# A change to a kernel

A Trainium2 kernel in Tile. Each change is traced through the code before it is run; then its result is given, and at the end why.

## The inputs

From the reference program:

~~~python
D_MODEL = 1024
BATCH = 1
SEQ = 512
DEPTH = 4
CTX_LEN = 256
GRID_W = 64
N_MIXERS = 3
N_CONV_LAYERS = (DEPTH + 2) // N_MIXERS
N_RWKV_LAYERS = (DEPTH + 1) // N_MIXERS
N_ATTN_LAYERS = DEPTH // N_MIXERS
CONV_WIDTH = 31
RWKV_HEAD = 64
RWKV_HEADS = D_MODEL // RWKV_HEAD
DECAY_LORA = 64
ICLR_LORA = 64
ATTN_HEAD = 128
ATTN_Q_HEADS = D_MODEL // 64
ATTN_KV_HEADS = ATTN_Q_HEADS // 2
ATTN_GROUP = ATTN_Q_HEADS // ATTN_KV_HEADS
ATTN_QW = ATTN_Q_HEADS * ATTN_HEAD
ATTN_KVW = ATTN_KV_HEADS * ATTN_HEAD
Q_BLOCK = 128
ROPE_THETA = 10000.0
AXIS_DIM = ATTN_HEAD // 2
NORM_EPS = 1e-6
LN_EPS = 1e-5
GN_EPS = 64e-5
kernel_name = "hybrid_conv_rwkv7_gqa_prefix_dit"
~~~

The reference program's inputs, by name, type and shape:

~~~text
x: float32 [1, 512, 1024]
c: float32 [1, 1024]
ctx: float32 [1, 256, 1024]
c_ctx: float32 [1024]
norm_g: float32 [4, 1024]
mod_w: float32 [4, 1024, 3072]
mod_b: float32 [4, 3072]
conv_w_in: float32 [2, 1024, 3072]
conv_dw: float32 [2, 31, 1024]
conv_db: float32 [2, 1024]
conv_ln_g: float32 [2, 1024]
conv_ln_b: float32 [2, 1024]
conv_w_out: float32 [2, 1024, 1024]
rwkv_mu: float32 [1, 6, 1024]
rwkv_w_r: float32 [1, 1024, 1024]
rwkv_w_k: float32 [1, 1024, 1024]
rwkv_w_v: float32 [1, 1024, 1024]
rwkv_w_g: float32 [1, 1024, 1024]
rwkv_w0: float32 [1, 2, 1024]
rwkv_w1: float32 [1, 2, 1024, 64]
rwkv_w2: float32 [1, 2, 64, 1024]
rwkv_a0: float32 [1, 2, 1024]
rwkv_a1: float32 [1, 2, 1024, 64]
rwkv_a2: float32 [1, 2, 64, 1024]
rwkv_k_k: float32 [1, 1024]
rwkv_k_a: float32 [1, 1024]
rwkv_r_k: float32 [1, 16, 64]
rwkv_ln_g: float32 [1, 1024]
rwkv_ln_b: float32 [1, 1024]
rwkv_w_o: float32 [1, 1024, 1024]
attn_w_in: float32 [1, 1024, 6144]
attn_q_g: float32 [1, 128]
attn_k_g: float32 [1, 128]
attn_w_out: float32 [1, 2048, 1024]
final_g: float32 [1024]
~~~

## The kernel

This version passes the check below. Parts that the changes do not touch are left out, as marked.

~~~python
from contextlib import ExitStack
import numpy as np
import concourse.bass as bass
import concourse.tile as tile
from concourse import mybir
F32 = mybir.dt.float32
F32R = mybir.dt.float32r
AF = mybir.ActivationFunctionType
ALU = mybir.AluOpType
AX = mybir.AxisListType
PSUM = bass.MemoryType.PSUM
DRAM = bass.MemoryType.DRAM
D = 1024
P = 128
NT = D // P
CTX = 256
SEQ = 512
TOK = CTX + SEQ
CW = 31
PAD = CW // 2
DEPTH = 4
C_ID, C_ONE, C_BLK, C_TRI, C_MASK, C_END = 0, 128, 256, 384, 512, 640
def shape_constants():
# ... lines 24 to 30 left out
    c[:, C_MASK:C_MASK + P] = np.tile(m, (2, 1))
# ... lines 32 to 41 left out
class Trunk:
    def __init__(self, tc, I, out, upto=DEPTH, dumps=None):
        self.tc, self.nc, self.I, self.out = tc, tc.nc, I, out
        self.upto, self.dumps = upto, dumps or {}
    marks = None
    def mark(self, label):
        if self.marks is not None:
            self.marks.append((int(self.nc.get_next_instruction_name()[2:]), label))
    def vec(self, name, n=1):
        b = self.vbase[name]
        return self.VT[:, b:b + NT * n]
    def load_vectors(self, ctx):
        nc, tc, I = self.nc, self.tc, self.I
        rows = []
        def add(name, ap, n):
            rows.append((name, ap, n * NT))
# ... lines 58 to 74 left out
        self.VT = self.cp.tile([P, nt * P], F32, name="VT")
        self.vbase = {}
        with tc.tile_pool(name="vr", bufs=1) as vp, tc.tile_pool(name="vps", bufs=2, space=PSUM) as vps:
            VR = vp.tile([P, nt, P], F32, name="VR")
# ... lines 79 to 89 left out
            for t in range(nt):
                ps = vps.tile([P, P], F32, name="vps")
                nc.tensor.transpose(ps, VR[:, t, :], self.ident)
                nc.vector.tensor_copy(self.VT[:, t * P:(t + 1) * P], ps)
    def wload(self, src, kt, cols, lo_eng):
        nc = self.nc
        n = kt * cols
        raw = self.wp.tile([P, 1024], F32, tag="wraw", name="wraw")
        nc.sync.dma_start(raw[:, :n].rearrange("p (k c) -> p k c", c=cols),
                          src.rearrange("(k p) c -> p k c", p=P))
        hi = self.wp.tile([P, 1024], F32R, tag="whi", name="whi")
        nc.scalar.activation(hi[:, :n], raw[:, :n], AF.Copy)
        lo = self.wp.tile([P, 1024], F32R, tag="wlo", name="wlo")
        lo_eng.tensor_tensor(out=lo[:, :n], in0=raw[:, :n], in1=hi.bitcast(F32)[:, :n], op=ALU.subtract)
        return (hi[:, :n].rearrange("p (k c) -> p k c", c=cols),
                lo[:, :n].rearrange("p (k c) -> p k c", c=cols))
    def mm3(self, segs, w, x, kt, m0=0, m=P, k0=0, first=True, last=True):
        nc = self.nc
        (wh, wl), (xh, xl) = w, x
        for k in range(kt):
            for i, (a, b) in enumerate(((wh, xh), (wh, xl), (wl, xh))):
                for ps, ts in segs:
                    nc.tensor.matmul(ps, a[:, k, m0:m0 + m], b[k0 + k][:, ts],
                                     start=first and k == 0 and i == 0,
                                     stop=last and k == kt - 1 and i == 2)
    def modulation(self, i):
# ... lines 116 to 118 left out
        for n in range(6):
            ps = self.ps_s.tile([P, 512], F32, tag="sm", name="mps")
            for h in range(2):
                raw = self.mp.tile([P, 4, 512], F32, tag="mraw", name="mraw")
# ... lines 123 to 128 left out
            row = self.mp.tile([2, 512], F32, tag="mrow", name="mrow")
            nc.vector.tensor_copy(row, ps[0:2, :])
            pt = self.ps_s.tile([P, 512], F32, tag="sm", name="mpt")
# ... lines 132 to 142 left out
    def shift_c(self, i, m, s):
        return self.modT[i][:, m, s:s + 1]
    def gate_c(self, i, m, s):
        return self.modT[i][:, 16 + m, s:s + 1]
    def stat_begin(self, lat_only=False):
        self.stat_ps = self.ps_b.tile([P, 1024], F32, tag="big", name="stat")
        self.stat_segs = [(0, CTX, SEQ)] if lat_only else [(0, CTX, SEQ), (512, 0, CTX)]
    def stat_add(self, m):
        nc = self.nc
        sq = self.tp.tile([P, TOK], F32, tag="sq", name="sq")
        for o, t0, n in self.stat_segs:
            nc.scalar.activation(sq[:, t0:t0 + n], self.xs(m, o // 512), AF.Square)
            nc.tensor.matmul(self.stat_ps[:, o:o + n], self.mean_m, sq[:, t0:t0 + n],
                             start=(m == 0), stop=(m == NT - 1))
    def stat_end(self):
        nc = self.nc
        self.rpool = ExitStack()
        rp = self.rpool.enter_context(self.tc.tile_pool(name="rp", bufs=1, side="right"))
        self.R = R = rp.tile([P, TOK], F32, tag="R", name="R", bufs=1)
        for o, t0, n in self.stat_segs:
            nc.scalar.activation(R[:, t0:t0 + n], self.stat_ps[:, o:o + n], AF.Sqrt, bias=self.eps_n)
            nc.vector.reciprocal(R[:, t0:t0 + n], R[:, t0:t0 + n])
    def segs_of(self, lat_only):
        return [(0, CTX, SEQ)] if lat_only else [(0, CTX, SEQ), (1, 0, CTX)]
    def normed(self, i, R, lat_only):
        nc = self.nc
        out = []
        for m in range(NT):
            hh, hl = self.hhi[:, m, :], self.hlo[:, m, :]
            t = self.tp.tile([P, TOK], F32, tag="t", name="t")
# ... lines 173 to 179 left out
    def conv_layer(self, i, j, lat_only, filler):
        nc, tc, I = self.nc, self.tc, self.I
# ... lines 182 to 195 left out
        with tc.tile_pool(name="cv", bufs=1) as cv, tc.tile_pool(name="cd", bufs=1, space=DRAM) as cd:
            SGD = [cd.tile([P, TOK], F32, name=f"SGD{m}", tag=f"SGD{m}") for m in range(NT)]
            Y = [cv.tile([P, nout], F32, name=f"Y{m}", tag=f"Y{m}") for m in range(NT)]
            hx = self.hx
            for m in range(NT):
                pss = []
                for part in (1, 0, 2):
                    w = self.wload(w_in[:, part * D + m * P: part * D + (m + 1) * P], NT, P, nc.gpsimd)
                    ps = self.ps_b.tile([P, 1024], F32, tag="big", name="cps")
# ... lines 205 to 208 left out
                th = cv.tile([P, 1024], F32, tag="th", name="th")
                nn = 512 + (0 if lat_only else CTX)
                nc.scalar.activation(th[:, :nn], pb[:, :nn], AF.Tanh, scale=0.5)
                yp = cv.tile([P, width], F32, tag="yp", name="yp", bufs=2)
# ... lines 213 to 219 left out
                sg = cv.tile([P, TOK], F32, tag="sg", name="sg", bufs=2)
# ... lines 221 to 227 left out
                a2 = cv.tile([P, nout], F32, tag="a2", name="a2")
                for q in range(npool):
# ... lines 230 to 233 left out
                    else:
                        a3 = cv.tile([P, nout], F32, tag="a3", name="a3")
# ... lines 236 to 245 left out
            pm = self.ps_b.tile([P, 1024], F32, tag="big", name="pm")
            pq = self.ps_b.tile([P, 1024], F32, tag="big", name="pq")
            for m in range(NT):
                sq = self.tp.tile([P, 783], F32, tag="sq", name="sqy")
# ... lines 250 to 258 left out
            mean = cv.tile([P, TOK], F32, tag="a2", name="mean")
            rs = cv.tile([P, TOK], F32, tag="a3", name="rs")
            m2 = self.tp.tile([P, TOK], F32, tag="t", name="m2")
# ... lines 262 to 266 left out
            for m in range(NT):
                z = self.tp.tile([P, TOK], F32, tag="t", name="z")
                sg = cv.tile([P, TOK], F32, tag="sg", name="sg2", bufs=2)
# ... lines 270 to 281 left out
    def out_proj(self, i, w_out, y, segs):
# ... lines 283 to 285 left out
        for m in range(NT):
            w = self.wload(w_out[:, m * P:(m + 1) * P], NT, P, nc.gpsimd)
            ps = self.ps_b.tile([P, 1024], F32, tag="big", name="ops")
# ... lines 289 to 297 left out
    def rwkv_layer(self, i, dr):
        nc, tc, I = self.nc, self.tc, self.I
        keep = lambda n: [dr.tile([P, TOK], F32, name=f"{n}{m}", tag=f"{n}{m}") for m in range(NT)]
        self.dv, self.dbv, self.dg, self.dy = (keep(n) for n in ("dv", "dbv", "dg", "dy"))
        self.dF = [dr.tile([P, 6, TOK], F32, name=f"dF{m}", tag=f"dF{m}") for m in range(NT)]
        self.dvar = dr.tile([2 * NT, TOK], F32, name="dvar", tag="dvar")
# ... lines 304 to 307 left out
        with tc.tile_pool(name="rk", bufs=1) as rk:
            self.T = [rk.tile([P, TOK], F32, name=f"T{d}", tag=f"T{d}") for d in range(2)]
# ... lines 310 to 314 left out
            self.MS = rk.tile([P, 4, NT], F32, name="MS")
# ... lines 316 to 321 left out
            self.KB = rk.tile([P, 2, NT], F32, name="KB")
            nc.vector.tensor_scalar(out=self.KB[:, 0, :], in0=ka, scalar1=-1.0, scalar2=2.0, op0=ALU.mult, op1=ALU.add)
            nc.vector.tensor_scalar(out=self.KB[:, 1, :], in0=ka, scalar1=0.5, scalar2=None, op0=ALU.mult)
            self.a0h = rk.tile([P, 2 * NT], F32, name="a0h")
# ... lines 326 to 336 left out
        with ExitStack() as c3:
            self.open_pools(c3)
            hp = c3.enter_context(tc.tile_pool(name="yp", bufs=1))
            yh = hp.tile([P, NT, TOK], F32R, name="yh")
            yl = hp.tile([P, NT, TOK], F32R, name="yl")
            rs = hp.tile([2 * NT, TOK], F32, name="rs")
# ... lines 343 to 346 left out
            sel = hp.tile([2 * NT, NT, P], F32, name="sel")
            nc.vector.tensor_copy(sel.rearrange("r m (a c) -> r (m a) c", c=64),
                                  self.ident[0:2 * NT, 0:2 * NT].unsqueeze(2).to_broadcast([2 * NT, 2 * NT, 64]))
            for m in range(NT):
                y = self.tp.tile([P, TOK], F32, tag="t", name="yt")
                nc.sync.dma_start(y, self.dy[m])
                g = self.tp.tile([P, 2, TOK], F32, tag="yg", name="yg")
                nc.sync.dma_start(g[:, 0, :], self.dbv[m])
                nc.sync.dma_start(g[:, 1, :], self.dg[m])
                pr = self.ps_b.tile([P, 1024], F32, tag="big", name="pr")
# ... lines 357 to 366 left out
    def rwkv_features(self, i, c1):
        nc, tc, I = self.nc, self.tc, self.I
        hp = c1.enter_context(tc.tile_pool(name="h1", bufs=1))
        self.mark("L1norm")
        W, MB = TOK + 3, 10
        H = [hp.tile([P, W], F32, name=f"H{m}", tag=f"H{m}") for m in range(NT)]
        XX = [hp.tile([P, W - 2], F32, name=f"XX{m}", tag=f"XX{m}") for m in range(NT)]
        segs = [(0, CTX + 1, CTX, SEQ), (1, 0, 0, CTX)]
        for m in range(NT):
# ... lines 376 to 382 left out
            t = self.tp.tile([P, 783], F32, tag="sq", name="nb")
# ... lines 384 to 389 left out
        fp = c1.enter_context(tc.tile_pool(name="f1", bufs=1))
        mu = self.vec("mu", 6)
        class Mix:
            def __init__(mx, n):
                mx.n, mx.h, mx.l = n, [], []
            def step(mx):
# ... lines 396 to 398 left out
                t = self.tp.tile([P, 783], F32, tag="mt", name="mt")
# ... lines 400 to 402 left out
                h = fp.tile([P, W - 2], F32R, tag="mh", name="mh", bufs=MB)
                nc.scalar.activation(h, t, AF.Copy)
                l = fp.tile([P, W - 2], F32R, tag="ml", name="ml", bufs=MB)
# ... lines 406 to 408 left out
            def all(mx):
                for _ in range(NT):
                    mx.step()
                return mx.h, mx.l
        self.mark("L1lora")
        def project(w, x):
            ps = self.ps_b.tile([P, 1024], F32, tag="big", name="pps")
            self.mm3([(ps[:, 0:CTX], slice(0, CTX)), (ps[:, 512:1024], slice(CTX + 1, CTX + 1 + SEQ))], w, x, NT)
            return ps
        psegs = [(0, 0, CTX), (512, CTX, SEQ)]
        def evac(dst, ps, f):
            for o, t0, n in psegs:
                f(dst[:, t0:t0 + n], ps[:, o:o + n], t0, n)
        def lora(x, name):
            wr = self.wp.tile([P, 1024], F32, tag="wraw", name="lraw")
            wv = wr.rearrange("p (k c) -> p k c", c=P)
            for d in range(2):
                nc.sync.dma_start(wv[:, :, 64 * d:64 * d + 64], I[name][0][d].rearrange("(k p) c -> p k c", p=P))
            hi = self.wp.tile([P, 1024], F32R, tag="whi", name="lhi")
            nc.scalar.activation(hi, wr, AF.Copy)
            lo = self.wp.tile([P, 1024], F32R, tag="wlo", name="llo")
            nc.vector.tensor_tensor(out=lo, in0=wr, in1=hi.bitcast(F32), op=ALU.subtract)
            return (hi.rearrange("p (k c) -> p k c", c=P), lo.rearrange("p (k c) -> p k c", c=P)), x
        def wcol(name, m):
            return self.wload(I[name][0][:, m * P:(m + 1) * P], NT, P, nc.vector)
# ... lines 434 to 447 left out
        HA, HB = slice(0, 64), slice(64, 128)
        m1, m4, mk, mv, mr, mg = (Mix(n) for n in (1, 4, 2, 3, 0, 5))
        A2 = fp.tile([P, D], F32, name="A2")
        nc.sync.dma_start(A2, I["rwkv_a2"][0].rearrange("d l c -> (d l) c"))
        AL = fp.tile([P, TOK], F32, name="AL")
# ... lines 453 to 465 left out
        def k_body(m, ps):
            k = self.tp.tile([P, TOK], F32, tag="t", name="k")
            evac(k, ps, lambda d, p, t0, n: nc.scalar.activation(d, p, AF.Copy))
            for n, h in ((1, HA), (0, HB)):
                nc.sync.dma_start(self.dF[m][h, n, :], k[h])
            kp = fp.tile([P, TOK], F32, tag="f0", name="kp", bufs=2)
            nc.gpsimd.tensor_scalar(out=kp, in0=k, scalar1=self.vec("k_k")[:, m:m + 1], scalar2=0.0, op0=ALU.mult, op1=ALU.add)
            sq = self.tp.tile([P, TOK], F32, tag="sq", name="ksq")
            nc.scalar.activation(sq, kp, AF.Square)
            return kp, sq
        def k_post(m, st):
            kp, sq = st
            pn = self.ps_b.tile([P, 1024], F32, tag="big", name="pn")
            rn = fp.tile([P, TOK], F32, tag="f1", name="rn")
            for o, t0, n in psegs:
                nc.tensor.matmul(pn[:, o:o + n], self.blk, sq[:, t0:t0 + n], start=True, stop=True)
                nc.scalar.activation(rn[:, t0:t0 + n], pn[:, o:o + n], AF.Sqrt, bias=self.eps_k)
            nc.vector.reciprocal(rn, rn)
            nc.gpsimd.tensor_tensor(out=kp, in0=kp, in1=rn, op=ALU.mult)
            for n, h in ((0, HA), (1, HB), (2, slice(0, P))):
                nc.sync.dma_start(self.dF[m][h, n, :], kp[h])
        last = phase("L1k", "rwkv_w_k", mk, mv, k_body, k_post, ahead)
        ahead = [wcol("rwkv_w_v", 0), wcol("rwkv_w_v", 1)]
        def v_body(m, ps):
            v = self.tp.tile([P, TOK], F32, tag="t", name="v")
            evac(v, ps, lambda d, p, t0, n: nc.scalar.activation(d, p, AF.Copy))
            nc.sync.dma_start(self.dv[m], v)
            if m == 0:
                last()
        def none(m, st):
            pass
        phase("L1v", "rwkv_w_v", mv, mr, v_body, none, ahead)
        ahead = [wcol("rwkv_w_r", 0), wcol("rwkv_w_r", 1)]
        def r_body(m, ps):
            r = self.tp.tile([P, TOK], F32, tag="t", name="r")
            evac(r, ps, lambda d, p, t0, n: nc.scalar.activation(d, p, AF.Copy))
            nc.sync.dma_start(self.dF[m][:, 3, :], r)
            ta = []
            for d in range(2):
                pa = self.ps_b.tile([P, 1024], F32, tag="big", name="pa")
                w = slice(64 * d, 64 * d + 64)
                t = fp.tile([P, TOK], F32, tag=f"f{d}", name=f"ta{d}", bufs=2 - d)
# ... lines 508 to 513 left out
            k = self.tp.tile([P, TOK], F32, tag="mt2", name="kl")
            for n, h in ((1, HA), (0, HB)):
                nc.sync.dma_start(k[h], self.dF[m][h, n, :])
            q = self.tp.tile([P, TOK], F32, tag="sq", name="q")
            nc.vector.scalar_tensor_tensor(out=q, in0=k, scalar=self.vec("r_k")[:, m:m + 1], in1=r, op0=ALU.mult, op1=ALU.mult)
            u = fp.tile([P, TOK], F32, tag="f2", name="u")
# ... lines 520 to 524 left out
        def r_post(m, q):
            pb = self.ps_b.tile([P, 1024], F32, tag="big", name="pb")
            v = self.tp.tile([P, TOK], F32, tag="mt2", name="vl")
            nc.sync.dma_start(v, self.dv[m])
            bv = fp.tile([P, TOK], F32, tag="f3", name="bv")
            for o, t0, n in psegs:
                nc.tensor.matmul(pb[:, o:o + n], self.blk, q[:, t0:t0 + n], start=True, stop=True)
                nc.vector.tensor_tensor(out=bv[:, t0:t0 + n], in0=pb[:, o:o + n], in1=v[:, t0:t0 + n], op=ALU.mult)
            nc.sync.dma_start(self.dbv[m], bv)
        last2 = phase("L1r", "rwkv_w_r", mr, mg, r_body, r_post, ahead)
        ahead = [wcol("rwkv_w_g", 0), wcol("rwkv_w_g", 1)]
        def g_body(m, ps):
            g = self.tp.tile([P, TOK], F32, tag="t", name="g")
            evac(g, ps, lambda d, p, t0, n: nc.scalar.activation(d, p, AF.Silu))
            nc.sync.dma_start(self.dg[m], g)
            if m == 0:
                last2()
        phase("L1g", "rwkv_w_g", mg, None, g_body, none, ahead)
    def rwkv_scan(self, c2):
        nc, tc = self.nc, self.tc
        C = 64
        HF = 384
        NQ = 6
        EH = -float(np.exp(-0.5))
        tr = c2.enter_context(tc.tile_pool(name="tr", bufs=1))
        sc = c2.enter_context(tc.tile_pool(name="scn", bufs=2))
        ds = c2.enter_context(tc.tile_pool(name="dsc", bufs=2, space=DRAM))
        ps = c2.enter_context(tc.tile_pool(name="pscan", bufs=1, space=PSUM))
        ident = self.ident
        A, B = slice(0, 64), slice(64, 128)
        self.mark("L1scan")
        RW = [sc.tile([P, P], F32, name=f"RW{d}{e}", tag=f"RW{d}{e}", bufs=1) for d in range(2) for e in range(2)]
# ... lines 557 to 560 left out
        ARP = sc.tile([P, NQ, 2 * P], F32, name="ARP", tag="ARP", bufs=1)
        nc.gpsimd.memset(ARP[A, :, P:], 0.0)
        nc.gpsimd.memset(ARP[B, :, 0:P], 0.0)
        V = [sc.tile([P, HF + 2 * C], F32, name=f"V{d}", tag=f"V{d}", bufs=1) for d in range(2)]
        for d in range(2):
            nc.gpsimd.memset(V[d][:, 0:C], 0.0)
            nc.gpsimd.memset(V[d][:, C + HF:], 0.0)
        blk2 = sc.tile([P, 2], F32, name="blk2", tag="blk2", bufs=1)
        nc.vector.tensor_copy(blk2, self.blk64[:, ::C])
        def pieces(h, d):
            if d == 0:
                return [(0, h * HF, HF)]
            return [(0, CTX + HF, HF - CTX), (HF - CTX, 0, CTX)] if h == 0 else [(0, CTX, HF)]
        def sm(name, tag="sm", bufs=2):
            return ps.tile([P, 512], F32, tag=tag, name=name, bufs=bufs)
        def aux(name):
            return sm(name, "aux")
        ch = lambda a: a.rearrange("p (q t) -> p q t", t=C)
        def feats(p, h, d, G):
            F = tr.tile([P, 5, HF], F32, tag="F", name="F")
# ... lines 581 to 592 left out
            for j in range(3):
                nc.tensor.matmul(pz[:, j * P:(j + 1) * P], self.T[d][:, h * HF + j * P:h * HF + (j + 1) * P], Rw,
                                 start=True, stop=True)
            yield
            sg = tr.tile([P, HF], F32, tag="sg", name="sg")
            nc.scalar.activation(sg, pz[:, :HF], AF.Tanh, scale=0.5)
            yield
            nc.vector.tensor_scalar(out=sg, in0=sg, scalar1=0.5, scalar2=0.5, op0=ALU.mult, op1=ALU.add)
# ... lines 601 to 604 left out
            def slot(s):
                M = tr.tile([P, HF], F32, tag="M", name="M")
                nc.gpsimd.tensor_scalar(out=M, in0=F[:, 4, :], scalar1=self.MS[:, 2 * s + 1, p:p + 1],
                                        scalar2=self.MS[:, 2 * s, p:p + 1], op0=ALU.mult, op1=ALU.add)
                nc.gpsimd.tensor_tensor(out=F[:, s, :], in0=F[:, s, :], in1=M, op=ALU.mult)
            slot(0)
            yield
            Dt = tr.tile([P, NQ, C + 1], F32, tag="Dt", name="Dt")
            iD = tr.tile([P, HF], F32, tag="sg", name="iD")
            nc.gpsimd.memset(Dt[:, :, 0:1], 1.0)
            nc.scalar.activation(Dt[:, :, 1:], ch(pc[:, :HF]), AF.Exp, scale=EH)
            slot(1)
            yield
            nc.scalar.activation(iD, pc[:, :HF], AF.Exp, scale=-EH)
            AR = sc.tile([P, NQ, 2, C], F32, tag="AR", name="AR", bufs=10)
            nc.gpsimd.tensor_tensor(out=AR[:, :, 0, :], in0=ch(fv[2]), in1=Dt[:, :, 0:C], op=ALU.mult)
            DC = sc.tile([P, NQ], F32, tag="DC", name="DC", bufs=10)
# ... lines 622 to 627 left out
            BK = tr.tile([P, NQ, 2, C], F32, tag="BK", name="BK")
# ... lines 629 to 632 left out
        def grams(p, h, d, G):
            BK = G["BK", h, d]
            GM = sc.tile([P, NQ, 2 * P], F32, tag="GM", name="GM", bufs=9)
            G["GM", h, d] = GM
            pg = {}
            def gram(u):
                if u % 2 == 0:
                    pg[u] = sm("pg").rearrange("p (e c) -> p e c", c=2 * P)
                nc.tensor.matmul(pg[u - u % 2][:, u % 2, :], BK[:, u].rearrange("p s t -> p (s t)"), ARP[:, u, :], start=True, stop=True)
            def mask(u):
                nc.vector.tensor_tensor(out=GM[:, u:u + 2, :].rearrange("p e (a c) -> p (e a) c", c=P),
                                        in0=pg[u].rearrange("p e (a c) -> p (e a) c", c=P),
                                        in1=self.mask.unsqueeze(1).to_broadcast([P, 4, P]), op=ALU.mult)
# ... lines 646 to 659 left out
            BKT = sc.tile([P, NQ, P], F32, tag="BKT", name="BKT", bufs=9)
            G["BKT", h, d] = BKT
            pt = {}
            def turn(u):
                pt[u] = sm("pt").rearrange("p (e c) -> p e c", c=P)
                for e in range(3):
                    nc.tensor.transpose(pt[u][:, e, :], BK[:, u + e].rearrange("p s t -> p (s t)"), ident)
# ... lines 667 to 673 left out
            yield
            nc.scalar.activation(BKT[:, 0:3, :], pt[0][:, 0:3], AF.Copy)
            turn(3)
            yield
            nc.scalar.activation(BKT[:, 3:6, :], pt[3][:, 0:3], AF.Copy)
            yield
        def values(p, h, G):
            VT = sc.tile([P, 2, NQ, P], F32, tag="VT", name="VT", bufs=3)
            G["VT", h] = VT
            pend = None
            for d in range(2):
                if d == 0:
                    dst = V[d][:, C:C + HF]
                else:
                    Vr = tr.tile([P, HF], F32, tag="Vr", name="Vr")
                    dst = Vr
                for o, t0, w in pieces(h, d):
                    nc.sync.dma_start(dst[:, o:o + w], self.dv[p][:, t0:t0 + w])
            yield
            for d in range(2):
                if d == 1:
                    nc.scalar.activation(V[d][:, C:C + HF], Vr[:, ::-1], AF.Copy)
                for w0, n in ((0, 4), (4, 3)):
                    pt = aux("pv").rearrange("p (e c) -> p e c", c=P)
                    for e in range(n):
                        w = w0 + e
                        nc.tensor.transpose(pt[:, e, :], V[d][:, w * C:(w + 2) * C], ident)
                    yield
                    na = min(n, NQ - w0)
                    nc.vector.tensor_copy(VT[B, d, w0:w0 + na, 0:C], pt[B, 0:na, 0:C])
                    b0 = 1 if w0 == 0 else 0
                    nc.scalar.activation(VT[A, d, w0 + b0 - 1:w0 + n - 1, C:2 * C], pt[A, b0:n, C:2 * C], AF.Copy)
                    yield
        def load_inverse(G):
            G["inst"] = inst = tr.tile([P, 32, 32], F32, tag="inst", name="inst")
            nc.sync.dma_start(inst[0:96], G["gd"].rearrange("a u s t -> (a u) s t"))
        def inverse(p, G):
            inst = G["inst"]
            Ti = tr.tile([P, 32, 32], F32, tag="Ti", name="Ti")
            nc.gpsimd.memset(Ti[0:96], 0.0)
            nc.gpsimd.memset(Ti[0:96].rearrange("p a b -> p (a b)")[:, ::33], 1.0)
            Tt = sc.tile([P, 24, C], F32, tag="Tt", name="Tt")
            G["Tt"] = Tt
            for hb in (1, 3):
                nc.gpsimd.memset(Tt[hb * 32:(hb + 1) * 32, :, 0:32], 0.0)
            yield
            for j in range(31):
                n, c = 31 - j, j + 1
                tm = tr.tile([P, 256], F32, tag="tm", name="tm")
                o = tm[0:96, 0:n * c].rearrange("p (a b) -> p a b", b=c)
                nc.vector.tensor_tensor(out=o, in0=inst[0:96, j, j + 1:32].unsqueeze(2).to_broadcast([96, n, c]),
                                        in1=Ti[0:96, j, 0:c].unsqueeze(1).to_broadcast([96, n, c]), op=ALU.mult)
                yield
                nc.vector.tensor_tensor(out=Ti[0:96, j + 1:32, 0:c], in0=Ti[0:96, j + 1:32, 0:c], in1=o, op=ALU.add)
                yield
            nc.vector.tensor_copy(inst[0:96], Ti[0:96].rearrange("p a b -> p b a"))
            td = ds.tile([4, 24, 32, 32], F32, tag="td", name="td")
            ttd = ds.tile([4, 24, 32, 32], F32, tag="ttd", name="ttd")
            nc.sync.dma_start(td.rearrange("a u s t -> (a u) s t"), Ti[0:96])
            nc.sync.dma_start(ttd.rearrange("a u s t -> (a u) s t"), inst[0:96])
            TP = tr.tile([P, 24, 32], F32, tag="TP", name="TP")
            for hb in range(4):
                rows = slice(hb * 32, (hb + 1) * 32)
                if hb % 2 == 0:
                    nc.sync.dma_start(TP[rows], td[hb].rearrange("u s t -> s u t"))
                c0 = (hb % 2) * 32
                nc.sync.dma_start(Tt[rows, :, c0:c0 + 32], ttd[hb].rearrange("u s t -> s u t"))
            G["TP"] = TP
            yield
        def inverse64(p, G):
            X = TP = G["TP"]
            Tt = G["Tt"]
            px = {}
            def left(g):
                px[g] = aux("px")
                for u in range(12):
                    GM = G["GM", g, u // 6]
                    for r0 in (0, 64):
                        nc.tensor.matmul(px[g][r0 + 32:r0 + 64, u * 32:(u + 1) * 32],
                                         GM[r0:r0 + 32, u % 6, r0 * 2 + 32:r0 * 2 + 64], TP[r0:r0 + 32, g * 12 + u, :],
                                         start=True, stop=True)
            def keep(g):
                for r0 in (32, 96):
                    r = slice(r0, r0 + 32)
                    nc.vector.tensor_copy(X[r, g * 12:g * 12 + 12, :], px[g][r, 0:384].rearrange("p (u c) -> p u c", c=32))
            def right(g):
                for u in range(12):
                    for r0 in (0, 64):
                        nc.tensor.matmul(px[g][r0:r0 + 32, u * 32:(u + 1) * 32], X[r0 + 32:r0 + 64, g * 12 + u, :],
                                         Tt[r0 + 32:r0 + 64, g * 12 + u, 32:64], start=True, stop=True)
            def store(g):
                for r0 in (0, 64):
                    r = slice(r0, r0 + 32)
                    nc.scalar.activation(Tt[r, g * 12:g * 12 + 12, 32:64], px[g][r, 0:384].rearrange("p (u c) -> p u c", c=32), AF.Copy)
            left(0)
            yield
            keep(0)
            left(1)
            yield
            keep(1)
            right(0)
            yield
            store(0)
            right(1)
            yield
            store(1)
            yield
        def place(p, h, G):
            for d in range(2):
                GM, AR = G["GM", h, d], G["AR", h, d]
                for hd, rows in ((0, A), (1, B)):
                    nc.scalar.activation(GM[rows, :, hd * P:hd * P + C], AR[rows, :, 0, :], AF.Copy)
                yield
        def scan(p, d, G):
            if d == 0:
                G["O"] = sc.tile([P, TOK], F32, tag="O", name="O")
            O, Tt = G["O"], G["Tt"]
            for i in range(12):
                h, q = divmod(i, NQ)
                VT, GM, AR, BKT = (G["VT", h], *(G[n, h, d] for n in ("GM", "AR", "BKT")))
                dc = G["DC", h, d][:, q:q + 1]
                hc = lambda hd: slice(hd * C, (hd + 1) * C)
                pc = ps.tile([P, 3, C], F32, tag=f"c{d}", name=f"c{d}")
                pO = ps.tile([P, C], F32, tag=f"o{d}", name=f"o{d}")
# ... lines 798 to 804 left out
                Z = sc.tile([P, C], F32, tag=f"Z{d}", name="Z", bufs=1)
                nc.scalar.activation(Z, pc[:, 0, :], AF.Copy)
                if 0 < i < 11:
                    SD = sc.tile([P, C], F32, tag=f"SD{d}", name="SD", bufs=1)
                    for hd, own in ((0, A), (1, B)):
                        nc.scalar.activation(SD[own], VT[own, d, q, hc(hd)], AF.Copy, scale=dc[own])
                yield
                tu = (h * 2 + d) * NQ + q
# ... lines 813 to 815 left out
                nc.vector.tensor_copy(VT[A, d, q, 0:C], pc[A, 1, :])
                nc.scalar.activation(VT[B, d, q, C:2 * C], pc[B, 1, :], AF.Copy)
                yield
                if i < 11:
# ... lines 820 to 825 left out
                if i < 11:
                    h2, q2 = divmod(i + 1, NQ)
                    for hd, own in ((0, A), (1, B)):
                        S = G["VT", h2][own, d, q2, hc(hd)]
# ... lines 830 to 836 left out
                if i in (0, 1, 4, 5, 6, 7):
                    nc.scalar.activation(oc, pO, AF.Copy)
                else:
                    nc.vector.tensor_tensor(out=oc, in0=pO, in1=oc, op=ALU.add)
                yield
        def centre(p, G):
            O = G["O"]
            n = CTX
            vr = tr.tile([2, TOK], F32, tag="vr", name="vr")
            pm, sq = {}, {}
            def mean(t):
                pm[t] = aux("gm")
                nc.tensor.matmul(pm[t][:, :n], self.blk64, O[:, t * n:(t + 1) * n], start=True, stop=True)
            def take(t):
                o = O[:, t * n:(t + 1) * n]
                nc.vector.tensor_tensor(out=o, in0=o, in1=pm[t][:, :n], op=ALU.subtract)
                sq[t] = tr.tile([P, n], F32, tag="osq", name="osq")
                nc.scalar.activation(sq[t], o, AF.Square)
            def var(t):
                nc.tensor.matmul(pm[t][0:2, n:2 * n], blk2, sq[t], start=True, stop=True)
            def keep(t):
                nc.scalar.activation(vr[:, t * n:(t + 1) * n], pm[t][0:2, n:2 * n], AF.Copy)
            mean(0)
            yield
            take(0)
            mean(1)
            yield
            var(0)
            yield
            keep(0)
            take(1)
            yield
            var(1)
            mean(2)
            yield
            keep(1)
            take(2)
            yield
            var(2)
            nc.sync.dma_start(self.dy[p], O)
            yield
            keep(2)
            nc.sync.dma_start(self.dvar[2 * p:2 * p + 2, :], vr)
            yield
        def named(g, label):
            while True:
                self.mark(label)
                try:
                    v = next(g)
                except StopIteration:
                    return
                yield v
        GS = [{} for _ in range(NT)]
        for p in range(NT):
            GS[p]["gd"] = ds.tile([4, 24, 32, 32], F32, tag="gd", name="gd", bufs=3)
        quarters = [(p, h, d) for p in range(NT) for h in range(2) for d in range(2)]
        empty = lambda: iter(())
        fg = [named(feats(*q, GS[q[0]]), f"feats{n}") for n, q in enumerate(quarters)]
        gg = [named(grams(*q, GS[q[0]]), f"grams{n}") for n, q in enumerate(quarters)]
        FEATS = {1: 0, 3: 1, 5: 2, 7: 3, 9: 4, 10: 5, 12: 6, 16: 7, 17: 8}
        GRAMS = (2, 4, 6, 8, 10, 12, 13, 14, 15)
        def stream():
            if fg:
                next(fg[0])
            for n in range(-1, len(quarters)):
                for s in range(18):
# ... lines 903 to 905 left out
                    else:
                        if s in GRAMS and n >= 0:
                            next(gg[n])
                        if s in FEATS and n + 1 < len(quarters):
                            next(fg[n + 1])
                    yield
        def side(p):
            nxt = 0 <= p + 1 < NT
            G = GS[p + 1] if nxt else None
            plan = {}
            def put(s, f):
                plan.setdefault(s, []).append(f)
            def run(g, slots):
                for s in slots:
                    put(s, lambda g=g: next(g, None))
            if p >= 1:
                run(named(centre(p - 1, GS[p - 1]), f"centre{p - 1}"), range(10, 18))
            if nxt:
                run(named(values(p + 1, 0, G), f"values{p + 1}"), range(0, 9))
                put(17, lambda: load_inverse(G))
                iv = named(inverse(p + 1, G), f"inverse{p + 1}")
                run(iv, (19, 51))
                run(named(values(p + 1, 1, G), f"values{p + 1}"), range(50, 59))
                run(named(inverse64(p + 1, G), f"inverse64{p + 1}"), range(63, 68))
                run(named(place(p + 1, 0, G), f"place{p + 1}"), range(68, 70))
                run(named(place(p + 1, 1, G), f"place{p + 1}"), range(70, 72))
            for s in range(72):
                if nxt and 20 <= s < 51:
                    next(iv)
                yield
                if nxt and 20 <= s < 51:
                    next(iv)
                for f in plan.get(s, ()):
                    f()
                yield
        ET = mybir.EngineType
        with tc.manual_schedule(engines={nc.tensor.engine, nc.vector.engine, nc.scalar.engine, nc.gpsimd.engine}):
            X = stream()
            for _ in range(4 * 18):
                next(X)
            for p in range(-1, NT):
                Y = side(p)
                chain = [named(scan(p, d, GS[p]), f"scan{p}") for d in range(2)] if p >= 0 else None
                for s in range(72):
                    if chain:
# ... lines 951 to 955 left out
                    next(Y)
            for _ in named(centre(NT - 1, GS[NT - 1]), f"centre{NT - 1}"):
                pass
    def open_x(self):
        self.xpool = ExitStack()
        self.xcpool = ExitStack()
        xp = self.xpool.enter_context(self.tc.tile_pool(name="xp", bufs=1, side="right"))
        self.xl = [xp.tile([P, SEQ], F32, name=f"xl{m}", tag=f"xl{m}") for m in range(NT)]
        xc = self.xcpool.enter_context(self.tc.tile_pool(name="xcp", bufs=1, side="right"))
        self.xc = [xc.tile([P, CTX], F32, name=f"xc{m}", tag=f"xc{m}") for m in range(NT)]
    def xs(self, m, s):
        return self.xc[m] if s else self.xl[m]
    def open_pools(self, c):
        self.ps_b = c.enter_context(self.tc.tile_pool(name="ps_b", bufs=3, space=PSUM))
        self.ps_s = c.enter_context(self.tc.tile_pool(name="ps_s", bufs=2, space=PSUM))
        self.wp = c.enter_context(self.tc.tile_pool(name="wp", bufs=3))
        self.tp = c.enter_context(self.tc.tile_pool(name="tp", bufs=2))
    def dump_x(self, name, s):
        if name not in self.dumps:
            return
        for m in range(NT):
            self.nc.sync.dma_start(self.dumps[name][m * P:(m + 1) * P, :], self.xs(m, s))
    def build(self, ctx):
        nc, tc, I = self.nc, self.tc, self.I
        self.cp = cp = ctx.enter_context(tc.tile_pool(name="const", bufs=1))
        C = cp.tile([P, C_END], F32, name="C")
# ... lines 982 to 984 left out
        self.mean_m = cp.tile([P, P], F32, name="mean_m")
        nc.vector.memset(self.mean_m, 1.0 / D)
        self.blk64 = cp.tile([P, P], F32, name="blk64")
        nc.vector.tensor_scalar(out=self.blk64, in0=self.blk, scalar1=1.0 / 64, scalar2=None, op0=ALU.mult)
        eps = cp.tile([P, 4], F32, name="eps")
# ... lines 990 to 992 left out
        self.modT = [cp.tile([P, 24, 2], F32, name=f"modT{i}", tag=f"modT{i}") for i in range(DEPTH)]
        self.gs = [cp.tile([P, NT, 2], F32, name=f"gs{i}", tag=f"gs{i}") for i in range(DEPTH)]
        self.load_vectors(ctx)
        self.sc = cp.tile([P, NT, 2], F32, name="sc")
# ... lines 997 to 1002 left out
        with ExitStack() as c0:
            self.open_pools(c0)
            self.mp = c0.enter_context(tc.tile_pool(name="mp", bufs=2))
            hp = c0.enter_context(tc.tile_pool(name="hp", bufs=1))
            self.hhi = hp.tile([P, NT, TOK], F32R, name="hhi")
            self.hlo = hp.tile([P, NT, TOK], F32R, name="hlo")
            self.hx = ([self.hhi[:, m, :] for m in range(NT)], [self.hlo[:, m, :] for m in range(NT)])
            mod0 = self.modulation(0)
            with tc.tile_pool(name="xin", bufs=2) as xin:
                for t in range(TOK // P):
                    xt = xin.tile([P, D], F32, name="xt")
                    src = I["ctx"][0][t * P:(t + 1) * P, :] if t < 2 else I["x"][0][(t - 2) * P:(t - 1) * P, :]
                    nc.sync.dma_start(xt, src)
                    for g in range(2):
                        ps = self.ps_s.tile([P, 512], F32, tag="sm", name="xps")
# ... lines 1018 to 1030 left out
            def fill():
                for i in range(1, DEPTH):
                    yield from self.modulation(i)
# ... lines 1034 to 1038 left out
        with tc.tile_pool(name="dr", bufs=1, space=DRAM) as dr:
# ... lines 1040 to 1048 left out
        with ExitStack() as c3:
            self.open_pools(c3)
            hp = c3.enter_context(tc.tile_pool(name="hp", bufs=1))
            self.hhi = hp.tile([P, NT, TOK], F32R, name="hhi3")
            self.hlo = hp.tile([P, NT, TOK], F32R, name="hlo3")
# ... lines 1054 to 1056 left out
    def final(self, c3):
        nc, tc = self.nc, self.tc
        self.mark("final")
        fp = c3.enter_context(tc.tile_pool(name="fp", bufs=2))
        fg = fp.tile([P, D], F32, name="fg", bufs=1)
        nc.sync.dma_start(fg, self.I["final_g"].rearrange("(a d) -> a d", a=1).partition_broadcast(P).rearrange("p a d -> p (a d)"))
        for t in range(SEQ // P):
            ps = self.ps_b.tile([P, D], F32, tag="big", name="fps")
            for m in range(NT):
                nc.tensor.transpose(ps[:, m * P:(m + 1) * P], self.xl[m][:, t * P:(t + 1) * P], self.ident)
            o = fp.tile([P, D], F32, tag="fo", name="fo")
            ss = fp.tile([P, 2], F32, tag="ss", name="ss")
            nc.scalar.activation(o, ps, AF.Square, accum_out=ss[:, 0:1])
            nc.scalar.activation(ss[:, 1:2], ss[:, 0:1], AF.Sqrt, scale=1.0 / D, bias=self.eps_n)
            nc.vector.reciprocal(ss[:, 1:2], ss[:, 1:2])
            nc.vector.scalar_tensor_tensor(out=o, in0=ps, scalar=ss[:, 1:2], in1=fg, op0=ALU.mult, op1=ALU.mult)
            nc.sync.dma_start(self.out[0][t * P:(t + 1) * P, :], o)
    def attn_layer(self, i):
        nc, tc, I = self.nc, self.tc, self.I
        HD, QW, KVW = 128, 2048, 1024
        SCALE = HD ** -0.5
        w_in, w_out = I["attn_w_in"][0], I["attn_w_out"][0]
        with ExitStack() as c:
            self.ps_b = c.enter_context(tc.tile_pool(name="aps_b", bufs=2, space=PSUM))
            sm = c.enter_context(tc.tile_pool(name="aps_s", bufs=4, space=PSUM))
            hp = c.enter_context(tc.tile_pool(name="ah", bufs=1))
            self.mark("L2norm")
            self.hhi = hp.tile([P, NT, TOK], F32R, name="hhi2")
            self.hlo = hp.tile([P, NT, TOK], F32R, name="hlo2")
            hx = ([self.hhi[:, m, :] for m in range(NT)], [self.hlo[:, m, :] for m in range(NT)])
            with tc.tile_pool(name="atp", bufs=2) as self.tp:
# ... lines 1088 to 1091 left out
            self.wp = c.enter_context(tc.tile_pool(name="awp", bufs=2))
            self.tp = c.enter_context(tc.tile_pool(name="atq", bufs=1))
            cs = c.enter_context(tc.tile_pool(name="acs", bufs=1))
            ap = c.enter_context(tc.tile_pool(name="ap", bufs=1))
            tabs = {}
            with tc.tile_pool(name="agn", bufs=1) as gp:
                rt = gp.tile([P, 2, 4, HD], F32, name="rt")
                for n in range(2):
                    nc.sync.dma_start(rt[:, n], I["rope"][n].rearrange("(t p) d -> p t d", p=P))
                for nm in ("q", "k"):
                    g = cs.tile([P, HD], F32, name=f"g{nm}", tag=f"g{nm}")
                    nc.sync.dma_start(g, I[f"attn_{nm}_g"].partition_broadcast(P).rearrange("p a d -> p (a d)"))
                    sw = gp.tile([P, HD], F32, name=f"sw{nm}", tag=f"sw{nm}")
# ... lines 1105 to 1107 left out
                    for n, gg in ((0, g), (1, sw)):
                        t = cs.tile([P, 4, HD], F32, name=f"tab{nm}{n}", tag=f"tab{nm}{n}")
# ... lines 1110 to 1112 left out
            def project_tok(c0, toks):
                banks = [sm.tile([P, 2, 256], F32, tag="sm", name="pj") for _ in range((len(toks) + 1) // 2)]
                outs = [(banks[n // 2][:, n % 2, :], t) for n, t in enumerate(toks)]
                for kh in range(2):
                    wh, wl = self.wload(w_in[kh * 512:(kh + 1) * 512, c0:c0 + 256], 4, 256, nc.gpsimd)
                    for n, (o, t) in enumerate(outs):
                        ts = slice(t * P, (t + 1) * P)
                        for k in range(4):
                            xh, xl = hx[0][kh * 4 + k][:, ts], hx[1][kh * 4 + k][:, ts]
                            for e, (a, b) in enumerate(((xh, wh), (xh, wl), (xl, wh))):
                                nc.tensor.matmul(o, a, b[:, k, :], start=kh == 0 and k == 0 and e == 0 and n % 2 == 0,
                                                 stop=kh == 1 and k == 3 and e == 2 and n % 2 == 1)
                return outs
            def rms_heads(outs, raw, ss):
                for n, (o, t) in enumerate(outs):
                    nc.vector.tensor_copy(raw[:, n, :], o)
                    for hd in range(2):
                        j = ap.tile([P, HD], F32, tag="junk", name="junk", bufs=2)
                        nc.scalar.activation(j, o[:, hd * HD:(hd + 1) * HD], AF.Square, accum_out=ss[:, n, hd:hd + 1])
            def rope_to(raw, ss, n, lt, nm):
                r = raw[:, n, :]
# ... lines 1134 to 1140 left out
                t1 = ap.tile([P, 2, HD], F32, tag="t1", name="t1")
                nc.vector.tensor_tensor(out=t1, in0=rv, in1=tabs[nm, 0][:, lt].unsqueeze(1).to_broadcast([P, 2, HD]), op=ALU.mult)
                t2 = ap.tile([P, 2, HD], F32, tag="t2", name="t2")
# ... lines 1144 to 1150 left out
            def split(hi, lo, src):
                nc.scalar.activation(hi, src, AF.Copy)
                nc.vector.tensor_tensor(out=lo, in0=src, in1=hi.bitcast(F32), op=ALU.subtract)
            def rstd(ss, n):
                nc.scalar.activation(ss[:, :n], ss[:, :n], AF.Sqrt, scale=1.0 / HD, bias=self.eps_n)
                nc.vector.reciprocal(ss[:, :n], ss[:, :n])
            for g in range(4):
                self.mark(f"L2kv{g}")
                outs = project_tok(QW + g * 256, range(6))
                rawk = ap.tile([P, 6, 256], F32, tag="rawk", name="rawk")
                ss = ap.tile([P, 6, 2], F32, tag="ssk", name="ssk")
                rms_heads(outs, rawk, ss)
                outs = project_tok(QW + KVW + g * 256, range(6))
                Vh = ap.tile([P, 6, 256], F32R, tag="Vh", name="Vh")
                Vl = ap.tile([P, 6, 256], F32R, tag="Vl", name="Vl")
# ... lines 1166 to 1170 left out
                Kh = ap.tile([P, 2, TOK], F32R, tag="Kh", name="Kh")
                Kl = ap.tile([P, 2, TOK], F32R, tag="Kl", name="Kl")
                for hd in range(2):
                    for t0, n in ((0, 4), (4, 2)):
                        pt = sm.tile([P, 4, P], F32, tag="sm", name="kt")
# ... lines 1176 to 1179 left out
                OGh = ap.tile([P, 4, SEQ], F32R, tag="OGh", name="OGh")
                OGl = ap.tile([P, 4, SEQ], F32R, tag="OGl", name="OGl")
# ... lines 1182 to 1184 left out
                def queries(kv):
                    outs = project_tok(g * 512 + kv * 256, range(2, 6))
                    rawq = ap.tile([P, 4, 256], F32, tag="rawq", name="rawq")
                    ss = ap.tile([P, 4, 2], F32, tag="ssq", name="ssq")
# ... lines 1189 to 1192 left out
                    for hd in range(2):
                        pt = sm.tile([P, 4, P], F32, tag="sm", name="qt")
                        for e in range(4):
                            nc.tensor.transpose(pt[:, e, :], rawq[:, e, hd * HD:(hd + 1) * HD], self.ident)
                        qh = ap.tile([P, SEQ], F32R, tag="qh", name="qh", bufs=2)
                        ql = ap.tile([P, SEQ], F32R, tag="ql", name="ql", bufs=2)
                        split(qh, ql, pt.rearrange("p a b -> p (a b)"))
                        heads[2 * kv + hd] = (qh, ql)
                def scores(n):
# ... lines 1202 to 1204 left out
                    for qt in range(4):
                        qs = slice(qt * P, (qt + 1) * P)
                        ps = self.ps_b.tile([P, 1024], F32, tag="big", name="sps")
# ... lines 1208 to 1210 left out
                        st = ap.tile([P, 4], F32, tag="st", name="st", bufs=4)
                        nc.vector.tensor_reduce(out=st[:, 0:1], in_=ps[:, :TOK], op=ALU.max, axis=AX.X)
                        nc.vector.tensor_scalar(out=st[:, 1:2], in0=st[:, 0:1], scalar1=-SCALE, scalar2=None, op0=ALU.mult)
                        p = ap.tile([P, TOK], F32, tag="P", name="Pm", bufs=4)
# ... lines 1215 to 1219 left out
                def attend(n, Pr):
                    kv = n // 2
                    w = self.wload(w_in[:, QW + 2 * KVW + (g * 4 + n) * HD:QW + 2 * KVW + (g * 4 + n + 1) * HD], NT, HD, nc.gpsimd)
                    pg = sm.tile([P, SEQ], F32, tag="sm", name="pgt")
                    self.mm3([(pg, slice(CTX, TOK))], w, hx, NT)
                    th = ap.tile([P, SEQ], F32, tag="th", name="th")
                    nc.scalar.activation(th, pg, AF.Tanh, scale=0.5)
                    nc.vector.scalar_tensor_tensor(out=th, in0=th, scalar=1.0, in1=pg, op0=ALU.add, op1=ALU.mult)
                    po = sm.tile([P, SEQ], F32, tag="sm", name="po")
                    for kt in range(6):
                        pt = sm.tile([P, 4, P], F32, tag="sm", name="ptp")
                        for qt in range(4):
                            nc.tensor.transpose(pt[:, qt, :], Pr[qt][:, kt * P:(kt + 1) * P], self.ident)
                        ph = ap.tile([P, SEQ], F32R, tag="ph", name="ph", bufs=2)
                        pl = ap.tile([P, SEQ], F32R, tag="pl", name="pl", bufs=2)
# ... lines 1235 to 1238 left out
                    og = ap.tile([P, SEQ], F32, tag="og", name="og")
# ... lines 1240 to 1252 left out
                for m2 in range(0, NT, 2):
                    w = self.wload(w_out[g * 512:(g + 1) * 512, m2 * P:(m2 + 2) * P], 4, 256, nc.gpsimd)
                    for e in range(2):
                        m = m2 + e
                        ps = sm.tile([P, SEQ], F32, tag="sm", name="pop")
# ... lines 1258 to 1264 left out
def trunk(tc, I, out, upto=DEPTH, dumps=None):
    with ExitStack() as ctx:
        t = Trunk(tc, I, out, upto, dumps)
        t.build(ctx)
        t.rpool.close()
        t.xcpool.close()
        t.xpool.close()
_INS = ['x', 'c', 'ctx', 'c_ctx', 'norm_g', 'mod_w', 'mod_b',
# ... lines 1273 to 1277 left out
def kernel(**inputs):
# ... lines 1279 to 1284 left out
    arrays, I = {}, {}
    for name, a in given.items():
        arrays[f"in_{name}_dram"] = a
        I[name] = nc.dram_tensor(f"in_{name}_dram", a.shape, mybir.dt.from_np(a.dtype), kind="ExternalInput").ap()
    out = nc.dram_tensor("out_0_dram", (1, SEQ, D), F32, kind="ExternalOutput").ap()
# ... lines 1290 to 1294 left out
~~~

## The check

Each version is built for the chip and then run in the instruction-level simulator with its race detector on. The run must end, and the outputs must be finite and agree with the reference within bounds. A version can fail by a data race, a semaphore race, a deadlock, NaN or inf, wrong values, a read of memory that it has not written, or a refusal by the build. The simulator fills memory that was never written with NaN and refuses most reads of bytes that still belong to an earlier tile. Tile gives a tile its slot at its first write; tiles of one tag take their slots in the order in which the code first writes them, while other ready work may be reordered; a deadlock over slots is found when the kernel is built. The race detector takes semaphore waits and drains, with what follows from them, as order. Queue order serves between TensorE's matmuls and transposes, except in the row-tile case below; on another engine it does not order a compute instruction's write after an earlier compute instruction's read, whatever the distance. It also counts as data races, when nothing orders them, two engines on one PSUM bank and 32-partition quadrant, reads included; two matmuls from different row tiles of one tiling mode into one bank and quadrant; and two Pool instructions in which different Q7 cores both read or both write the same 16 partitions, the cores being counted from each operand's start partition. A wait on an engine's compute instruction covers its earlier compute instructions. Most reads of SBUF or PSUM bytes last written under another tensor's name are refused, padding included.

## Change 1, to the kernel above

~~~diff
--- before.py
+++ after.py
@@ -691,8 +691,6 @@
                     nc.sync.dma_start(dst[:, o:o + w], self.dv[p][:, t0:t0 + w])
             yield
             for d in range(2):
-                if d == 1:
-                    nc.scalar.activation(V[d][:, C:C + HF], Vr[:, ::-1], AF.Copy)
                 for w0, n in ((0, 4), (4, 3)):
                     pt = aux("pv").rearrange("p (e c) -> p e c", c=P)
                     for e in range(n):
@@ -703,6 +701,8 @@
                     nc.vector.tensor_copy(VT[B, d, w0:w0 + na, 0:C], pt[B, 0:na, 0:C])
                     b0 = 1 if w0 == 0 else 0
                     nc.scalar.activation(VT[A, d, w0 + b0 - 1:w0 + n - 1, C:2 * C], pt[A, b0:n, C:2 * C], AF.Copy)
+                    if d == 0 and w0 == 0:
+                        nc.scalar.activation(V[1][:, C:C + HF], Vr[:, ::-1], AF.Copy)
                     yield
         def load_inverse(G):
             G["inst"] = inst = tr.tile([P, 32, 32], F32, tag="inst", name="inst")
@@ -850,30 +850,42 @@
             def take(t):
                 o = O[:, t * n:(t + 1) * n]
                 nc.vector.tensor_tensor(out=o, in0=o, in1=pm[t][:, :n], op=ALU.subtract)
-                sq[t] = tr.tile([P, n], F32, tag="osq", name="osq")
-                nc.scalar.activation(sq[t], o, AF.Square)
             def var(t):
                 nc.tensor.matmul(pm[t][0:2, n:2 * n], blk2, sq[t], start=True, stop=True)
             def keep(t):
                 nc.scalar.activation(vr[:, t * n:(t + 1) * n], pm[t][0:2, n:2 * n], AF.Copy)
+            def square(t):
+                sq[t] = tr.tile([P, n], F32, tag="osq", name="osq")
+                nc.scalar.activation(sq[t], O[:, t * n:(t + 1) * n], AF.Square)
             mean(0)
             yield
+            mean(1)
+            yield
             take(0)
-            mean(1)
+            yield
+            take(1)
+            square(0)
+            yield
             yield
             var(0)
             yield
+            yield
             keep(0)
-            take(1)
+            square(1)
+            yield
+            mean(2)
             yield
             var(1)
-            mean(2)
+            yield
+            take(2)
             yield
             keep(1)
-            take(2)
+            square(2)
+            nc.sync.dma_start(self.dy[p], O)
+            yield
             yield
             var(2)
-            nc.sync.dma_start(self.dy[p], O)
+            yield
             yield
             keep(2)
             nc.sync.dma_start(self.dvar[2 * p:2 * p + 2, :], vr)
@@ -919,13 +931,13 @@
                 for s in slots:
                     put(s, lambda g=g: next(g, None))
             if p >= 1:
-                run(named(centre(p - 1, GS[p - 1]), f"centre{p - 1}"), range(10, 18))
+                run(named(centre(p - 1, GS[p - 1]), f"centre{p - 1}"), range(2, 18))
             if nxt:
-                run(named(values(p + 1, 0, G), f"values{p + 1}"), range(0, 9))
+                run(named(values(p + 1, 0, G), f"values{p + 1}"), [0] + list(range(18, 26)))
                 put(17, lambda: load_inverse(G))
                 iv = named(inverse(p + 1, G), f"inverse{p + 1}")
                 run(iv, (19, 51))
-                run(named(values(p + 1, 1, G), f"values{p + 1}"), range(50, 59))
+                run(named(values(p + 1, 1, G), f"values{p + 1}"), [40] + list(range(52, 60)))
                 run(named(inverse64(p + 1, G), f"inverse64{p + 1}"), range(63, 68))
                 run(named(place(p + 1, 0, G), f"place{p + 1}"), range(68, 70))
                 run(named(place(p + 1, 1, G), f"place{p + 1}"), range(70, 72))
~~~

### Trace

1. The diff, hunk by hunk.
 - `values`: the ACT copy `V[1][:, C:C + HF] <- Vr[:, ::-1]` leaves the head of the d=1 trip and goes behind the VT[A] copy of d=0, w0=0. It touches V[1] and Vr (pool tr, one buffer).
 - `centre`: the Square leaves `take` for a new `square(t)` (tag osq, one buffer). The order of mean/take/var/keep is redrawn with more yields. It touches aux PSUM (two banks), O, osq, and vr; the `dy` DMA moves up.
 - `side`: centre runs in slots 2..17; `values(p+1, 0)` in 0 and 18..25; `values(p+1, 1)` in 40 and 52..59.

2. Do the call counts still match the yields? `values` yields once after the DMAs, then twice for each of 4 (d, w0) trips: 9. Slots `[0] + list(range(18, 26))` give 9 calls, and `[40] + list(range(52, 60))` also 9.
 The new `centre`, counted by its yields: mean0 (1), mean1 (2), take0 (3), take1 and square0 (4), empty (5), var0 (6), empty (7), keep0 and square1 (8), mean2 (9), var1 (10), take2 (11), keep1, square2 and dy (12), empty (13), var2 (14), empty (15), keep2 and dvar (16). `range(2, 18)` makes 16 calls, so the dvar store is reached. Counts agree. The final centre after the loop is drained whole.

3. Is `V[1]` written before its transposes, and from a defined `Vr`? Call 1 of `values` binds `Vr` in the d=1 trip and issues `nc.sync.dma_start(dst[:, o:o + w], ...)`. For h=0 the pieces are (0, 640, 128) and (128, 0, 256): columns 0..383, all of Vr. For h=1 the piece is (0, 256, 384): all of it too. Call 2 (slot 18) transposes V[0]; call 3 (slot 19) evacuates and then copies Vr into V[1], once, since the condition is d == 0 and w0 == 0. Calls 4 and 5 finish d=0; call 6 (slot 22) is the first transpose of V[1]. Written two calls ahead; the zero edges C columns wide were memset at setup. The write follows the DMA by a tracked RAW on Vr.

4. Does the earlier write of V[1] land on data still needed? Its previous readers are the d=1 transposes of the preceding `values` call. For h=0 these ended in slots 56..59 of the previous side; for h=1 (copy in slot 53) they ended by slot 25. All come earlier in PE program order, and the ACT write carries a tracked WAR on PE. The source reversal and the operand kinds are unchanged: ACT, SBUF to SBUF. Vr itself is refilled in slot 40 after the slot-19 read, and in slot 0 of the next side after the slot-53 read. One buffer suffices.

5. V[0] is loaded in slots 0 and 40. The readers before slot 40 are the d=0 transposes of slots 18 and 20; before slot 0 they are those of slots 52 and 54 of the previous side. The wait goes backwards in program order, so a longer lead of the DMA forms no cycle.

6. Do the VT slots (bufs=3) hold with the delay? VT(p+1, 0) is first written in slot 19, while VT(p, 0) and VT(p, 1) are live: three. Its slot was VT(p-1, 1)'s, whose scan ended with side p-1. VT(p+1, 1) is first written in slot 53 and needs VT(p, 0), read by scan steps i=0..5 (half of the 12 steps spread over 72 slots, about slot 35). The old first write was in slot 51, so the demand is now later. Scan p+1 starts after slot 71; both VTs are complete by 25 and 59. For side -1 there is no chain and the same holds.

7. Is aux (2 banks) ever asked for a third tile? Centre: pm0 at call 1, pm1 at call 2, pm2 at call 9, after keep0 at call 8. pm2 takes pm0's bank. pm1's last access is keep1 at call 12, pm2's keep2 at call 16 (slot 17). The first pv of `values` is in slot 18, one live at a time; the second `values` ends in slot 59 and `inverse64` begins in 63. No printed aux user overlaps centre, as slot 0 of `values` only issues DMAs. The `grams` uses printed are `sm("pg")` and `sm("pt")`. The tag of `pz` and `pc` in `feats` is left out; were it aux, the span from call 2 to call 8 (slots 3..9) would matter. The verdict does not guess at that.

8. Do the osq tiles follow in turn? square0 (call 4) after take0 (call 3); var0 reads at 6; square1 writes at 8; var1 reads at 10; square2 at 12; var2 at 14. Each slot reuse comes after the PE read in program order, with ACT waiting on PE. square1 reads O[256:512] after take1 (call 4), square2 reads O[512:768] after take2 (call 11). No square sees uncentred data.

9. PSUM hazards in the new order. var0 writes pm0[0:2, 256:512] with start=True, in the same bank as mean0's columns. By the Trainium skill's PSUM page, start clears written-bits, not data, and mean0 was consumed by take0 before that anyway. The DVE read in take0 and the PE write in var0 share a bank and are one tile, so Tile serializes them; the same covers keep0 on ACT. take1 reads pm1, a different bank from pm0. While mean2 writes pm0's old bank, its release waits for keep0. var1 on pm1 comes behind take1. No unordered pair.

10. Is O complete when centre now starts at slot 2 instead of 10? `chain` is rebuilt for each p, so every scan instruction of p-1 that is ever emitted precedes side p. mean0 therefore follows the last O write in trace order, and the tracked RAW supplies the wait. O has two buffers: O(p) is being written during side p while O(p-1) is centred; O(p+1) starts in the next side, after the dy DMA of slot 13. Does that DMA precede any edit of O? take2 is call 11, dy is in call 12, and square2 only reads. It stores all 768 centred columns.

11. vr (one buffer) is written by keep0, keep1 and keep2 in three 256-column parts, then stored; the previous store is a full side earlier, and the write carries its wait. Slot 17 also runs `load_inverse`, untouched by vr or osq. `inverse` interleaving with `values` in 19..25 shares only engines: DVE copies of pv and DVE steps of Ti have no common tile, and both run in program order.

12. Weighing: every moved access keeps its producer ahead of it, counts match, and slot demand stays within bufs. The riskiest new access is the early write of V[1] from Vr, closed by call 6 being the first transpose of V[1] and by the Vr DMA of call 1. The remaining doubt is the unseen PSUM tag in `feats`. The forecast is a pass.

Verdict before the run: it passes the check (chance of passing: 90 in 100).

### Result

The version passed the check.

## Why change 1 passed

A near version deadlocked:

~~~text
DeadlockException: Deadlock detected!
Tile Vr_8709 (needed by I-8710, InstDMACopy from kernel.py::691) is waiting for a slot of tag 'Vr' (without tag= or offset=, a tile's tag is its name) of pool 'tr' (bufs=1); all of that tag's slots are held by Vr_8157.
Tile F_8368 (needed by I-8369, InstDMACopy from kernel.py::582) is waiting for a slot of tag 'F' (without tag= or offset=, a tile's tag is its name) of pool 'tr' (bufs=1); all of that tag's slots are held by F_8141.
Tile gm_8222 (needed by I-8223, InstMatmult from kernel.py::849) is waiting for a slot of tag 'aux' of pool 'pscan' (bufs=2); all of that tag's slots are held by gm_8178, gm_8186.
[cut]
~~~

From that version to this one:

~~~diff
--- before.py
+++ after.py
@@ -867,21 +867,24 @@
             square(0)
             yield
+            yield
+            var(0)
+            yield
+            yield
+            keep(0)
+            square(1)
+            yield
             mean(2)
             yield
-            var(0)
-            yield
-            keep(0)
+            var(1)
+            yield
             take(2)
-            square(1)
-            yield
-            nc.sync.dma_start(self.dy[p], O)
-            yield
-            var(1)
             yield
             keep(1)
             square(2)
+            nc.sync.dma_start(self.dy[p], O)
             yield
             yield
             var(2)
+            yield
             yield
             keep(2)
@@ -929,7 +932,7 @@
                     put(s, lambda g=g: next(g, None))
             if p >= 1:
-                run(named(centre(p - 1, GS[p - 1]), f"centre{p - 1}"), range(2, 15))
+                run(named(centre(p - 1, GS[p - 1]), f"centre{p - 1}"), range(2, 18))
             if nxt:
-                run(named(values(p + 1, 0, G), f"values{p + 1}"), [0] + list(range(15, 23)))
+                run(named(values(p + 1, 0, G), f"values{p + 1}"), [0] + list(range(18, 26)))
                 put(17, lambda: load_inverse(G))
                 iv = named(inverse(p + 1, G), f"inverse{p + 1}")
~~~

The place closest to breaking is tag `aux` in pool `pscan`, with two banks. `mean(t)` takes one bank per t, and that bank stays held through `take`, `var` and `keep`, because `var` and `keep` use columns n to 2n of the same tile. So `mean(2)` needs a bank that only `keep(0)` can free first.

In this version `keep(0)` is call 8 and `mean(2)` call 9; `var(0)`, the TensorE write that `keep(0)` reads, is call 6. The chain closes without turning back.

The near version issued `mean(2)` ahead of `var(0)`. The message matches: `gm_8222`, needed by Matmult I-8223, waits on `aux` while `gm_8178` and `gm_8186` hold both banks. That these are `mean(2)` waiting on `mean(0)` and `mean(1)` is read from the lines. `mean(2)` waits for `keep(0)`, `keep(0)` for `var(0)`, and `var(0)` stands behind `mean(2)` on TensorE, whose order appears fixed by `tc.manual_schedule`. The Vr and F waits are likely downstream. The deciding rule, slots of a tag held until released, comes from the code and message.

The moved `V[1]` copy holds too: it runs in call 3, before the first d=1 transpose in call 6.

On a chip. No chip run of this version is shown, and a pass in the simulator leaves that open.

The trace in hindsight. The forecast was right, and step 7 decided it: pm2 comes at call 9, after keep0 at call 8. Step 12 ranked the `V[1]` write as riskiest, though the near run shows the `aux` order was the tighter place.

Two numbers are false. Step 3, "Written two calls ahead": the copy is in call 3 and the first d=1 transpose in call 6, three calls ahead. Step 6, "The old first write was in slot 51": the third call of `range(50, 59)` is slot 52. The new slot 53 is still later.

Step 7 left open the tag of `pz` and `pc` in `feats`; the pass settles that `aux` does not deadlock here. Step 10 leaned on partly left-out lines of the main loop.

To carry over. When a hand-ordered schedule moves allocations of a tag with few PSUM slots, check that the last access of the tile whose slot is reused, and everything that access waits for, is issued before the new tile's first write on the same engine.
